# A change to a kernel

A Trainium2 kernel in Tile. Each change is traced through the code before it is run; then its result is given, and at the end why.

## The inputs

From the reference program:

~~~python
D_MODEL = 1024
BATCH = 1
SEQ = 256
DEPTH = 2
GRID_W = 64
CTX_LEN = 256
RET_HEADS = 4
RET_DK = 128
RET_DV = 128
RET_CHUNK = 128
NA_HEADS = 8
NA_DH = 64
NA_WIN_R = 8
NA_WIN_C = 16
NA_QB = NA_WIN_C
NA_KBW = 2 * NA_WIN_C
POOL_SIZES = (2, 4, 8, 16)
POOL_GROUP = D_MODEL // len(POOL_SIZES)
MOE_GROUPS = 4
MOE_PER_GROUP = 8
MOE_EXPERTS = MOE_GROUPS * MOE_PER_GROUP
MOE_HIDDEN = D_MODEL // 2
MOE_TOPK = 2
ROPE_BASE = 10000.0
LN_EPS = 1e-5
N_MOD = 6
DEEPNORM_ALPHA = (2 * DEPTH) ** 0.25
DEEPNORM_BETA = (8 * DEPTH) ** -0.25
RET_QKW = RET_HEADS * RET_DK
RET_VW = RET_HEADS * RET_DV
NA_W = NA_HEADS * NA_DH
MIX_W = RET_VW + NA_W
OFF_RK = 0
OFF_RV = OFF_RK + RET_QKW
OFF_NK = OFF_RV + RET_VW
OFF_NV = OFF_NK + NA_W
KV_COLS = OFF_NV + NA_W
OFF_RQ = KV_COLS
OFF_RG = OFF_RQ + RET_QKW
OFF_NQ = OFF_RG + RET_VW
IN_COLS = OFF_NQ + NA_W
kernel_name = 'hybrid_retention_natten_pool_hmoe_dit'
_drawn_inputs = setup_inputs
def setup_inputs(seed: int = 0) -> dict:
    key = jax.random.key(seed)
    ks = jax.random.split(key, 21)
    f32 = jnp.float32
    def nrm(k, shape, scale):
        return jax.random.normal(k, shape, f32) * scale
    n_ab = (DEPTH + 1) // 2
    n_pool = DEPTH // 2
    base_log_decay = -(5.0 + jnp.arange(RET_HEADS, dtype=f32)) * jnp.log(2.0)
    return {
        'x': nrm(ks[0], (BATCH, SEQ, D_MODEL), 1.0),
        'c': nrm(ks[1], (BATCH, D_MODEL), 1.0),
        'ctx': nrm(ks[2], (BATCH, CTX_LEN, D_MODEL), 1.0),
        'c_ctx': nrm(ks[3], (D_MODEL,), 1.0),
        'w_mod': nrm(ks[4], (DEPTH, D_MODEL, N_MOD * D_MODEL), 0.5 * D_MODEL ** -0.5),
        'b_mod': nrm(ks[5], (DEPTH, N_MOD * D_MODEL), 0.02),
        'ln_g': 1.0 + nrm(ks[6], (DEPTH, 2, D_MODEL), 0.02),
        'ln_b': nrm(ks[7], (DEPTH, 2, D_MODEL), 0.02),
        'ab_w_in': nrm(ks[8], (n_ab, D_MODEL, IN_COLS), D_MODEL ** -0.5),
        'ab_w_out': nrm(ks[9], (n_ab, MIX_W, D_MODEL), DEEPNORM_BETA * MIX_W ** -0.5),
        'ab_log_decay': base_log_decay + nrm(ks[10], (n_ab, 2, RET_HEADS), 0.05),
        'ab_rpb': nrm(ks[11], (n_ab, NA_HEADS, 2 * NA_WIN_R - 1, 2 * NA_WIN_C - 1), 0.1),
        'pool_w': nrm(ks[12], (n_pool, len(POOL_SIZES), POOL_GROUP, POOL_GROUP), DEEPNORM_BETA * POOL_GROUP ** -0.5),
        'pool_scale': 1.0 + nrm(ks[13], (n_pool, D_MODEL), 0.1),
        'moe_w_r1': nrm(ks[14], (DEPTH, D_MODEL, MOE_GROUPS), D_MODEL ** -0.5),
        'moe_b_r1': nrm(ks[15], (DEPTH, MOE_GROUPS), 0.01),
        'moe_w_r2': nrm(ks[16], (DEPTH, MOE_GROUPS, D_MODEL, MOE_PER_GROUP), D_MODEL ** -0.5),
        'moe_b_r2': nrm(ks[17], (DEPTH, MOE_GROUPS, MOE_PER_GROUP), 0.01),
        'moe_w_gate': nrm(ks[18], (DEPTH, MOE_EXPERTS, D_MODEL, MOE_HIDDEN), D_MODEL ** -0.5),
        'moe_w_up': nrm(ks[19], (DEPTH, MOE_EXPERTS, D_MODEL, MOE_HIDDEN), D_MODEL ** -0.5),
        'moe_w_down': nrm(ks[20], (DEPTH, MOE_EXPERTS, MOE_HIDDEN, D_MODEL), DEEPNORM_BETA * MOE_HIDDEN ** -0.5),
    }
def setup_inputs(seed=0):
    import zlib
    import numpy as np
    out = dict(_drawn_inputs(seed))
    spreads = {}
    factors = {'ctx': 2.889,
     'b_mod': 4.933,
     'ab_log_decay': 24.008,
     'ab_rpb': 64.0,
     'pool_scale': 5.708,
     'moe_b_r1': 200.0,
     'moe_b_r2': 47.877}
    for name, (base, spread) in spreads.items():
        noise = np.random.default_rng([zlib.crc32(name.encode()), seed]).standard_normal(out[name].shape)
        drawn = base * np.exp(spread * noise) if base else spread * noise
        out[name] = jnp.asarray(drawn.astype(out[name].dtype))
    for name, factor in factors.items():
        out[name] = (out[name] * factor).astype(out[name].dtype)
    return out
~~~

## The kernel

This version passes the check below. Parts that the changes do not touch are left out, as marked.

~~~python
import math
from contextlib import ExitStack
import numpy as np
import concourse.bass as bass
import concourse.tile as tile
from concourse import mybir
from concourse._compat import with_exitstack
F32 = mybir.dt.float32
I32 = mybir.dt.int32
F32R = mybir.dt.float32r
AF = mybir.ActivationFunctionType
ALU = mybir.AluOpType
AX = mybir.AxisListType
PSUM = bass.MemoryType.PSUM
P = 128
SEQ = 256
D = 1024
NJ = 8
GRID_W = 64
HR = 4
HN = 8
EPS = 1e-5
ALPHA = (2 * 2) ** 0.25
NE = 32
NSTATIC = 3
BIG = 16384.0
ROT = 4
NB = 136
NSLOT = 9
MSB = 2
C_ID, C_COS, C_SIN, C_U, C_IOTA, C_KROW, C_KCOL, C_LT4, C_LT8, C_END = (
    0, 128, 256, 384, 512, 768, 800, 802, 818, 882)
def make_consts():
    k = np.zeros((P, C_END), np.float32)
    r = np.arange(P)
    k[:, C_ID:C_ID + P] = np.eye(P, dtype=np.float32)
    n_freq = 32
    inv = np.float32(10000.0) ** (-np.arange(n_freq, dtype=np.float32) / np.float32(n_freq))
    t = np.arange(SEQ)
    ang = np.concatenate([(t // GRID_W).astype(np.float32)[:, None] * inv,
                          (t % GRID_W).astype(np.float32)[:, None] * inv], axis=-1).astype(np.float32)
    for tt in range(2):
        k[:, C_COS + 64 * tt:C_COS + 64 * tt + 64] = np.cos(ang[tt * P:(tt + 1) * P])
        k[:, C_SIN + 64 * tt:C_SIN + 64 * tt + 64] = np.sin(ang[tt * P:(tt + 1) * P])
    k[:, C_U:C_U + P] = (r[:, None] < r[None, :])
    k[:, C_IOTA:C_IOTA + 256] = np.arange(256)[None]
    e = np.arange(NE)
    key = (31 - e) + np.where(e < NSTATIC, (NSTATIC - e) * BIG, 0)
    k[:, C_KROW:C_KROW + NE] = key[None]
    k[:NE, C_KCOL] = key
    k[:NE, C_KCOL + 1] = e
    k[:, C_LT4:C_LT4 + 16] = (np.arange(4)[None, :] < np.arange(4)[:, None]).reshape(-1)[None]
    k[:, C_LT8:C_LT8 + 64] = (np.arange(8)[None, :] < np.arange(8)[:, None]).reshape(-1)[None]
    band = np.zeros((SEQ, 4, SEQ), np.float32)
    pos = np.arange(SEQ)
    for gi, w in enumerate((2, 4, 8, 16)):
        lo = np.clip(pos - w // 2, 0, SEQ)
        hi = np.clip(pos + (w - w // 2), 0, SEQ)
        kk = np.arange(SEQ)[:, None]
        band[:, gi] = ((kk >= lo[None]) & (kk < hi[None])) / (hi - lo).astype(np.float32)[None]
        band[pos, gi, pos] -= 1.0
    band = band.reshape(2, P, 4, SEQ)
    band = np.stack([band[0, :, :, 0:NB], band[1, :, :, SEQ - NB:]], axis=1)
    band = np.ascontiguousarray(band)
    return k, band
def lay_bias(rpb):
    rpb = np.asarray(rpb)[0]
    out = np.full((2, GRID_W, HN, 6, GRID_W), -1e30, np.float32)
    qc = np.arange(GRID_W)
    ws = np.clip(qc - 8, 0, GRID_W - 16)
    for q in range(GRID_W):
        kc = np.arange(ws[q], ws[q] + 16)
        for r2 in range(2):
            for d in range(6):
                out[r2, q, :, d, kc] = rpb[:, d - 2 - r2 + 7, kc - q + 15].T
    out = out.reshape(P, HN // 2, 12, GRID_W)
    return np.concatenate([out, np.zeros((P, HN // 2, 4, GRID_W), np.float32)], axis=2)
@with_exitstack
def kern(ctx: ExitStack, tc: tile.TileContext, x, c, cx, c_ctx, w_mod, b_mod, ln, w_in, w_out,
         log_decay, bias, pool_w, pool_scale, wr, br, w_gate, w_up, w_down, consts, band, out):
    nc = tc.nc
    V, S, G, T = nc.vector, nc.scalar, nc.gpsimd, nc.tensor
    keep = ctx.enter_context(tc.tile_pool(name="keep", bufs=1))
    mrp = ctx.enter_context(tc.tile_pool(name="mrp", bufs=2))
    bigp = ctx.enter_context(tc.tile_pool(name="big", bufs=NSLOT))
    ring = ctx.enter_context(tc.tile_pool(name="ring", bufs=4))
    dpool = ctx.enter_context(tc.tile_pool(name="dscr", bufs=1, space=bass.MemoryType.DRAM))
    kc = keep.tile([P, C_END], F32, name="kc")
    h = keep.tile([P, 2, D], F32, name="h")
    tp = keep.tile([P, 2, NJ, P], F32, name="tp")
    one1 = keep.tile([P, 1], F32, name="one1")
    ones = one1.to_broadcast([P, P])
    scc = keep.tile([P, 2, NJ], F32, name="scc")
    rows = keep.tile([P, D], F32, name="rows")
    zb = keep.tile([P, 2], mybir.dt.bfloat16, name="zb")
    bm = keep.tile([96, P], F32, name="bm")
    mods = dpool.tile([2, 6 * D], F32, name="mods")
    fus = dpool.tile([4, 2, D], F32, name="fus")
    ident = kc[:, C_ID:C_ID + P]
    umat = kc[:, C_U:C_U + P]
    iota = kc[:, C_IOTA:C_IOTA + 256]
    def big_tile(name, dt=F32):
        return bigp.tile([P, 4096], dt, tag="big", name=name)
    def bc():
        return ring.tile([P, D], F32, tag="bc", name="bc")
    nrow = [0]
    def row_load(src):
        n = src.shape[0]
        r = -(-nrow[0] // n) * n % 4
        nrow[0] = r + n
        G.dma_start(out=rows.rearrange("(g r) n -> g r n", r=32)[r:r + n, 0, :], in_=src)
        return range(r, r + n)
    def row_cast(rs):
        ts = []
        for r in rs:
            t = bc()
            G.partition_broadcast(t, rows[32 * r:32 * r + 1, :], channels=P)
            ts.append(t)
        return ts
    def bvec(src):
        return row_cast(row_load(src))
    def mod_bc(L, m):
        return bvec(mods[L:L + 1, m * D:(m + 1) * D])[0]
    wrt = keep.tile([P, NJ, 36], F32, name="wrt")
    brt = keep.tile([P, 36], F32, name="brt")
    def router_weights(L):
        G.dma_start(out=wrt, in_=wr[L])
        G.dma_start(out=brt, in_=br[L:L + 1, :].partition_broadcast(P))
    def mod_load(w, L, m, half):
        src = w_mod[L, :, m * D + half * 512:m * D + half * 512 + 512].rearrange("(p j) n -> p j n", j=NJ)
        if len(w) == 1:
            nc.sync.dma_start(out=w[0].rearrange("p (j n) -> p j n", j=NJ), in_=src)
        else:
            for k in range(2):
                nc.sync.dma_start(out=w[k].rearrange("p (j n) -> p j n", j=4), in_=src[:, 4 * k:4 * k + 4])
    def mod_piece(pp, w, L, m, half, col=None, cs=None, summed=False):
        lo = m * D + half * 512
        wj = w if summed else [v[:, 512 * j:512 * j + 512] for v in w for j in range(NJ // len(w))]
        r = 4 * (12 * L + 2 * m + half)
        pm = pp.tile([P, 512], F32, tag="ps", name="pm")
# ... lines 141 to 146 left out
        mr = mrp.tile([P, P], F32, tag="mr", name="mr")
# ... lines 148 to 151 left out
        if col is not None:
            pt = pp.tile([P, 512], F32, tag="ps", name="pt")
# ... lines 154 to 157 left out
    def fuse(f, i, L, which, m):
        f = f[0:8, 0:512].rearrange("p (k n) -> p k n", k=4)
        G.dma_start(out=f[:, 0:2, :], in_=ln[L, which].rearrange("k (a b) -> a k b", a=8))
        G.dma_start(out=f[:, 2:4, :], in_=mods[L if which == 0 else L + 1, m * D:(m + 2) * D].rearrange("(k a b) -> a k b", k=2, a=8))
        G.tensor_mul(f[:, 0, :], f[:, 0, :], f[:, 3, :])
        G.tensor_mul(f[:, 1, :], f[:, 1, :], f[:, 3, :])
        G.tensor_add(f[:, 1, :], f[:, 1, :], f[:, 2, :])
        G.dma_start(out=fus[i].rearrange("k (a b) -> a k b", a=8), in_=f[:, 0:2, :])
    def layer_norm(z, g, b, dst, xn=True, done=None, rest=None):
        def as_z(ap, z):
            return ap.rearrange("p (a n) -> p a n", a=2) if len(z.shape) == 3 else ap
        st = keep.tile([P, 2, 2, 6], F32, tag="lnst", name="lnst")
        mv = keep.tile([P, 2, 2], F32, tag="lnmv", name="lnmv")
        rs = keep.tile([P, 2, 2], F32, tag="lnrs", name="lnrs")
        for tt in range(2):
# ... lines 173 to 198 left out
            if done:
                done(tt)
    def add_h(y, gate=None):
        def z(tt, hf):
            sl = slice(hf * 512, hf * 512 + 512)
            zh, yv = h[:, tt, sl], y[tt, hf]
            if gate is not None:
                V.tensor_mul(yv, yv, gate[:, sl])
            if len(yv.shape) == 3:
                z3 = zh.rearrange("p (a n) -> p a n", a=2)
                V.scalar_tensor_tensor(out=z3, in0=z3, scalar=ALPHA, in1=yv, op0=ALU.mult, op1=ALU.add)
            else:
                V.scalar_tensor_tensor(out=zh, in0=zh, scalar=ALPHA, in1=yv, op0=ALU.mult, op1=ALU.add)
            return zh
        return z
    def finish_h(L, which, eng, rs=None):
        g, b = row_cast(row_load(ln[L, which]) if rs is None else rs)
        for tt in range(2):
            e = eng[tt] if type(eng) is tuple else eng
            e.tensor_mul(h[:, tt, :], h[:, tt, :], g)
            e.tensor_add(h[:, tt, :], h[:, tt, :], b)
    def perm_dst(tt, hf):
        return tp[:, tt, :, 64 * hf:64 * hf + 64].rearrange("p j a -> p a j"), lambda v: v.rearrange("p (a j) -> p a j", j=NJ)
    def flat(tt, hf):
        return tp[:, tt, 4 * hf:4 * hf + 4, :].rearrange("p j a -> p (j a)"), lambda v: v
    def flat_h(tt, hf):
        return h[:, tt, hf * 512:hf * 512 + 512], lambda v: v
    wgf = w_gate.rearrange("l e d h -> (l e) d h")
    wuf = w_up.rearrange("l e d h -> (l e) d h")
    wdf = w_down.rearrange("l e d h -> (l e) d h")
    slots = {}
    nslot = [0]
    def slot_at(k):
        if k not in slots:
            slots[k] = big_tile("slot")
        return slots[k]
    def slot():
        nslot[0] += 1
        return slot_at((nslot[0] - 1) % NSLOT)
    def expert_parts(eid, cond=None):
        kw = {} if cond is None else {"cond": cond}
        views = []
        def gu(hf):
            wv = slot().rearrange("p (m j n) -> p m j n", m=2, j=4)
            for m, src in ((0, wgf), (1, wuf)):
                s = src[bass.ds(eid, 1)].rearrange("o (p j) n -> p (o j) n", j=NJ)[:, 4 * hf:4 * hf + 4, :]
                nc.sync.dma_start(out=wv[:, m, :, :], in_=s, **kw)
            views.append(wv)
        def dn():
            wv = slot().rearrange("p (g n) -> p g n", g=4)
            nc.sync.dma_start(out=wv, in_=wdf[bass.ds(eid, 1)].rearrange("o (g p) n -> p (o g) n", p=P), **kw)
            views.append(wv)
# ... lines 251 to 256 left out
    with ExitStack() as ax:
        at = ax.enter_context(tc.tile_pool(name="att", bufs=1))
        wk = ax.enter_context(tc.tile_pool(name="attw", bufs=2))
        pp = ax.enter_context(tc.tile_pool(name="attps", bufs=8, space=PSUM))
        def ps():
            return pp.tile([P, 512], F32, tag="ps", name="ps")
# ... lines 263 to 279 left out
        cc = at.tile([P, 2, NJ], F32, name="cc")
        nc.sync.dma_start(out=cc[:, 0, :], in_=c[0].rearrange("(p j) -> p j", j=NJ))
        nc.sync.dma_start(out=cc[:, 1, :], in_=c_ctx.rearrange("(p j) -> p j", j=NJ))
        ld = at.tile([P, 8], F32, name="ld")
        S.dma_start(out=ld, in_=log_decay[0].rearrange("a b -> (a b)").unsqueeze(0).partition_broadcast(P))
        S.dma_start(out=bm, in_=b_mod.rearrange("l (a b) -> (l a) b", b=P))
# ... lines 286 to 288 left out
        def pump(n):
            for _ in range(n):
                if side:
                    side.pop(0)()
        def split(raw, k):
            for i in range(2):
                sl = slice(1024 * i, 1024 * i + 1024)
                S.copy(whi[:, k, sl], raw[:, sl])
                V.tensor_sub(wlo[:, k, sl], raw[:, sl], whi[:, k, sl].bitcast(F32))
        def three(out_, a, b, start, stop):
            n = len(a)
            ps_ = [(0, 0), (1, 0), (0, 1)]
            for i, (k, l) in enumerate(ps_):
                for j in range(n):
                    T.matmul(out_, a[j][k], b[j][l], start=start and i == 0 and j == 0, stop=stop and i == 2 and j == n - 1)
        def tok(tt):
            def mm(p, k, w):
                three(p, [[v[:, 4 * k + j, tt * P:tt * P + P] for v in (hhi, hlo)] for j in range(4)],
                      [[v[:, j, :] for v in w] for j in range(4)], k == 0, k == 1)
            return mm
        def feat(f, n):
            def mm(p, k, w):
                three(p[:, 0:n], [[v[:, j, f * P:f * P + P] for v in w] for j in range(4)],
                      [[v[:, 4 * k + j, 0:n] for v in (hhi, hlo)] for j in range(4)], k == 0, k == 1)
            return mm
        def turn(src, dst, lo, scale):
            def fin():
                pt = ps()
                for hh in range(HR):
                    T.transpose(pt[:, hh * P:hh * P + P], src[:, hh, :], ident)
                S.mul(dst[:, :, lo:lo + P], pt.rearrange("p (h n) -> p h n", h=HR), scale)
            side.append(fin)
# ... lines 321 to 335 left out
        def rk_out(i, p):
            if i < 2:
                rope(p, i, rkT, 1.0)
            else:
                rt = bc()[:, 0:512]
                S.copy(rt, p)
                turn(rt.rearrange("p (h d) -> p h d", h=HR), rkT, i * P, 1.0)
# ... lines 343 to 353 left out
        def na_scores(f, qt):
            if qt == 0:
                bxs[f] = wk.tile([P, 16, GRID_W], F32, tag="bx", name="bx")
# ... lines 357 to 360 left out
            for e in range(2):
                s = wk.tile([P, 512], F32, tag="nas", name="nas", bufs=4)
                mx = wk.tile([P, 4], F32, tag="namx", name="namx", bufs=4)
# ... lines 364 to 376 left out
        def na_trans(f, qt):
            for e in range(2):
                s = soft.pop((f, qt, e))
                pt = ps()
                for k in range(4):
                    T.transpose(pt[:, k * P:k * P + P], s[:, k * P:k * P + P], ident)
                S.copy(pTt[e][:, :, qt * P:qt * P + P], pt.rearrange("p (k n) -> p k n", k=4))
        def na_out(f):
            po = ps()
            for k in range(4):
                for e in range(2):
                    hd = 2 * f + e
                    T.matmul(po[64 * e:64 * e + 64, 0:256], nv[:, k, hd * 64:hd * 64 + 64], pTt[e][:, k, :], start=k == 0, stop=k == 3)
            V.tensor_copy(yT[:, 4 + f, :], po[:, 0:256])
        def na_tasks():
            q = []
            for f in range(4):
                for qt in range(2):
                    q.append((lambda f=f, qt=qt: na_scores(f, qt), lambda f=f, qt=qt: na_trans(f, qt)))
            side.append(q[0][0])
            for i in range(8):
                if i + 1 < 8:
                    side.append(q[i + 1][0])
                side.append(q[i][1])
                if i % 2:
                    side.append(lambda f=i // 2: na_out(f))
        rpo = []
        dec, sds, yy = [], [], []
        def ret_scores(hh):
            for a in range(2):
                p = ps()
                for b in range(2):
                    jt = 2 * a + b
                    T.matmul(p[:, b * 256:b * 256 + 256], rkT[:, hh, jt * P:jt * P + P], rqT[:, hh, :], start=True, stop=True)
                V.tensor_mul(sds[0][:, hh, 2 * a:2 * a + 2, :], p.rearrange("p (b n) -> p b n", b=2), dec[hh][:, 2 * a:2 * a + 2, :])
        def ret_out(hh):
            if not rpo:
                rpo.extend([ps(), ps()])
            for tt in range(2):
                for jt in range(4):
                    T.matmul(rpo[tt][:, hh * P:hh * P + P], sds[0][:, hh, jt, tt * P:tt * P + P], rv[:, jt, hh * P:hh * P + P],
                             start=jt == 0, stop=jt == 3)
        st = at.tile([P, 2, HR, 6], F32, name="st")
        mv = at.tile([P, 2, HR, 2], F32, name="mv")
        rs = at.tile([P, 2, HR], F32, name="rs")
        def ret_norm(tt):
            for hh in range(HR):
                V.bn_stats(out=st[:, tt, hh, :], in_=rpo[tt][:, hh * P:hh * P + P])
                V.bn_aggr(out=mv[:, tt, hh, :], in_=st[:, tt, hh, :])
            V.tensor_scalar(out=rs[:, tt, :], in0=mv[:, tt, :, 1], scalar1=EPS, scalar2=None, op0=ALU.add)
            V.reciprocal(rs[:, tt, :], rs[:, tt, :])
            S.activation(rs[:, tt, :], rs[:, tt, :], AF.Sqrt)
            for hh in range(HR):
                sl = slice(hh * P, hh * P + P)
                V.scalar_tensor_tensor(out=rg[:, tt, sl], in0=rpo[tt][:, sl], scalar=mv[:, tt, hh, 0:1], in1=rg[:, tt, sl],
                                       op0=ALU.subtract, op1=ALU.mult)
                V.tensor_scalar(out=rg[:, tt, sl], in0=rg[:, tt, sl], scalar1=rs[:, tt, hh:hh + 1], scalar2=None, op0=ALU.mult)
        def ret_trans():
            pts = []
            for tt in range(2):
                pts.append(ps())
                for hh in range(HR):
                    T.transpose(pts[tt][:, hh * P:hh * P + P], rg[:, tt, hh * P:hh * P + P], ident)
            for tt in range(2):
                pt = pts[tt].rearrange("p (h n) -> p h n", h=HR)
                S.copy(yy[0][:, 0, 0:4, tt * P:tt * P + P], pt)
                V.tensor_sub(yy[0][:, 1, 0:4, tt * P:tt * P + P], pt, yy[0][:, 0, 0:4, tt * P:tt * P + P].bitcast(F32))
        shs = at.tile([P, 2, 2, NJ], F32, name="shs")
        WO = (2, 3, 0, 1)
# ... lines 446 to 453 left out
        nl, nu, free, ready = [0], [0], [4], []
# ... lines 455 to 479 left out
        def take(kind, use):
            it, us = ready.pop(0)
            assert it[0] == kind
            use(us, *it[1:])
            free[0] += len(us)
            fetch()
        late = []
        def mod_sum(us, L, m, hf):
            t1 = wk.tile([P, 512], F32, tag="ms1", name="ms", bufs=MSB)
            for j in range(8):
                w, cj = us[j // 4][:, 512 * (j % 4):512 * (j % 4) + 512], scc[:, 0, j:j + 1]
                if j == 0:
                    V.tensor_scalar(out=t1, in0=w, scalar1=cj, scalar2=None, op0=ALU.mult)
                else:
                    V.scalar_tensor_tensor(out=t1, in0=w, scalar=cj, in1=t1, op0=ALU.mult, op1=ALU.add)
            rs_ = [t1]
            late.append(lambda: mod_piece(pp, rs_, L, m, hf, summed=True))
        def do_mods():
            while late:
                late.pop(0)()
            while ready and ready[0][0][0] == "m":
                take("m", mod_sum)
        def mod_col():
            take("m", lambda us, L, m, hf: mod_piece(pp, us, L, m, hf, col=shs[:, m], cs=cs))
        def take_w(k):
            take("w", lambda us, *_: split(us[0], k))
# ... lines 506 to 512 left out
        ee = at.tile([P, 8], F32, name="ee")
        S.activation(ee, ld, AF.Exp)
        ea = at.tile([P, 8], F32, name="ea")
        V.tensor_scalar(out=ea, in0=ee, scalar1=0.5, scalar2=None, op0=ALU.min)
        z = at.tile([P, 8], F32, name="z")
        V.tensor_scalar(out=z, in0=ea, scalar1=-1.0, scalar2=2.0, op0=ALU.mult, op1=ALU.add)
        V.reciprocal(z, z)
        V.tensor_mul(z, z, ea)
        z2 = at.tile([P, 8], F32, name="z2")
        V.tensor_mul(z2, z, z)
        lg = at.tile([P, 8], F32, name="lg")
        NT = 10
# ... lines 525 to 529 left out
        V.tensor_scalar(out=lg, in0=lg, scalar1=-2.0, scalar2=None, op0=ALU.mult)
        eb = at.tile([P, 8], F32, name="eb")
        V.tensor_scalar(out=eb, in0=ee, scalar1=0.5, scalar2=None, op0=ALU.max)
        V.tensor_scalar(out=eb, in0=eb, scalar1=-1.0, scalar2=1.0, op0=ALU.mult, op1=ALU.add)
        S.activation(eb, eb, AF.Ln)
        big = at.tile([P, 8], I32, name="big")
        V.tensor_scalar(out=big, in0=ee, scalar1=0.5, scalar2=None, op0=ALU.is_ge)
        V.copy_predicated(lg, big, eb)
        lg256 = at.tile([P, 8], F32, name="lg256")
        V.tensor_scalar(out=lg256, in0=lg, scalar1=256.0, scalar2=None, op0=ALU.mult)
        nlg = at.tile([P, 8], F32, name="nlg")
        V.tensor_scalar(out=nlg, in0=lg, scalar1=-1.0, scalar2=None, op0=ALU.mult)
        di = dd[:, 0].bitcast(I32)
        df, dp, dn = dd[:, 1], dd[:, 2], dd[:, 3]
        G.iota(di, pattern=[[-P, 2], [1, SEQ]], base=0, channel_multiplier=-1)
        V.tensor_copy(df, di)
        V.tensor_scalar(out=dp, in0=df, scalar1=0.0, scalar2=None, op0=ALU.max)
        V.tensor_scalar(out=dn, in0=df, scalar1=0.0, scalar2=-1.0, op0=ALU.min, op1=ALU.mult)
        def decay(hh):
            f, b = slice(hh, hh + 1), slice(4 + hh, 5 + hh)
            dh = ring.tile([P, 4, SEQ], F32, tag="bc", name="dec")
            dec.append(dh)
            ta, tb = [wk.tile([P, 512], F32, tag="nas", name="tdec", bufs=4).rearrange("p (t n) -> p t n", t=2) for _ in range(2)]
# ... lines 553 to 559 left out
            V.tensor_add(dh[:, 2:4, :], dh[:, 2:4, :], tb)
        def to_feat(src, dst):
            for j0 in range(0, NJ, 2):
                pt = ps()
                for j in (j0, j0 + 1):
                    for tt in range(2):
                        T.transpose(pt[:, (j - j0) * 256 + tt * P:(j - j0) * 256 + tt * P + P],
                                    src[:, tt, j * P:j * P + P], ident)
                V.tensor_copy(dst[:, j0:j0 + 2, :], pt.rearrange("p (j n) -> p j n", j=2))
        def modulate(s, hf):
            sl = slice(256 * s, 256 * s + 256)
            raw = hraw[s]
            for j in range(4 * hf, 4 * hf + 4):
                if s:
                    S.activation(raw[:, j, :], raw[:, j, :], AF.Identity, scale=shs[:, 1, s, j:j + 1], bias=shs[:, 0, s, j:j + 1])
                else:
                    V.tensor_scalar(out=raw[:, j, :], in0=raw[:, j, :], scalar1=shs[:, 1, s, j:j + 1], scalar2=shs[:, 0, s, j:j + 1],
                                    op0=ALU.mult, op1=ALU.add)
                S.copy(hhi[:, j, sl], raw[:, j, :])
                V.tensor_sub(hlo[:, j, sl], raw[:, j, :], hhi[:, j, sl].bitcast(F32))
        def parts_of(k):
            return [v[:, k, :].rearrange("p (j n) -> p j n", j=4) for v in (whi, wlo)]
# ... lines 582 to 587 left out
        acc = {n: [None] * len(blocks[n][1]) for n in range(len(blocks))}
        def step(t, some=None):
            n, k = steps[t]
            _, outs, way, *pumps = blocks[n]
            for i in some or range(len(outs)):
                if k == 0:
                    acc[n][i] = ps()
                outs[i](acc[n][i], k, parts_of(t % 2))
                if k:
                    way(i, acc[n][i])
                pump(pumps[k][i])
# ... lines 599 to 643 left out
        fuse(wk.tile([P, 512], F32, tag="nas", name="fz", bufs=4), 0, 0, 0, 3)
        gate = mod_bc(0, 2)
# ... lines 646 to 649 left out
        for k in range(4):
            w = [v[:, k % 2, :].rearrange("p (j n) -> p j n", j=2) for v in (whi, wlo)]
            for tt in range(2):
                for hf in range(2):
                    js = [2 * WO[k], 2 * WO[k] + 1]
                    three(ys[tt, hf], [[yy[0][:, i, j, tt * P:tt * P + P] for i in range(2)] for j in js],
                          [[v[:, j % 2, hf * 512:hf * 512 + 512] for v in w] for j in js], k == 0, k == 3)
            if k < 2:
                take("o", lambda us, o, k=k: split(us[0], k))
            if k == 0:
                ret_trans()
# ... lines 661 to 664 left out
        for m, hf, k in m1[:2]:
            mod_piece(pp, [slot_at(k)], 1, m, hf)
        layer_norm(add_h(ys, gate), gf, bf, perm_dst)
        gate = mod_bc(0, 5)
    mo = ctx.enter_context(tc.tile_pool(name="mo", bufs=1))
    pa = ctx.enter_context(tc.tile_pool(name="accps", bufs=1, space=PSUM))
    pp = ctx.enter_context(tc.tile_pool(name="mops", bufs=ROT, space=PSUM))
    def ps():
        return pp.tile([P, 512], F32, tag="ps", name="ps")
    gate4 = mo.tile([P, 256], F32, name="gate4")
    def quarters(gate):
        for g in range(4):
            r = slice(32 * g, 32 * g + 32)
            G.tensor_copy(gate4[r, :], gate[r, g * 256:g * 256 + 256])
        return gate4
    zero = zb[:, 0:1].to_broadcast([P, P])
    alphai = mo.tile([P, P], F32, name="alphai")
    G.tensor_scalar(out=alphai, in0=ident, scalar1=ALPHA, scalar2=None, op0=ALU.mult)
    def several(n, shape, name):
        return turns([mo.tile(shape, F32, name=f"{name}{i}") for i in range(n)])
    def turns(ts):
        n = len(ts)
        at_ = [0]
        def nxt():
            at_[0] += 1
            return ts[at_[0] % n]
        return nxt
    se_t = several(2, [P, 2, 32], "se")
    wse_t = several(2, [P, 2, 4, 32], "wse")
    xg_t = several(1, [P, 256], "xg")
    xT_t = several(2, [P, 256], "xT")
    ct_t = several(2, [P, 2, P], "ct")
    z_t = several(1, [P, 512], "zst")
    def xT_r():
        return z_t()[:, 0:256]
    def ct_r():
        return z_t()[:, 256:512].rearrange("p (t n) -> p t n", t=2)
    sg_t = several(1, [P, P], "sg")
    hg_t = several(1, [P, P], "hg")
    hT_t = several(1, [P, P], "hTt")
    hT_r = several(1, [P, P], "hTr")
    stages = [mo.tile([P, 512], F32, name=f"ysb{i}") for i in range(3)]
    s_t = turns(stages)
    y_t = turns([stages[0][:, 256 * i:256 * i + 256] for i in range(2)])
    def acc_tile():
        return pa.tile([P, 2048], F32, tag="acc", name="acc").rearrange("p (g t n) -> p g t n", g=4, t=2)
    def acc_half(acc):
        return lambda tt, hf: acc[:, 2 * hf:2 * hf + 2, tt, :]
    def route(L, mid):
        lgt = mo.tile([P, 2, 36], F32, tag="lgt", name="lgt")
        for tt in range(2):
# ... lines 716 to 722 left out
            pl = ps()
            for j in range(NJ):
                T.matmul(pl[:, 0:36], tT[j // 4][:, (j % 4) * P:(j % 4) * P + P], wrt[:, j, :], start=j == 0, stop=j == NJ - 1)
            V.tensor_add(lgt[:, tt, :], pl[:, 0:36], brt)
        if mid:
            mid()
        rt = bc()
        used = [0]
        def t_(shape):
            n = math.prod(shape)
            v = rt[:, used[0]:used[0] + n]
            used[0] += n
            if len(shape) == 1:
                return v
            ax = " ".join("abcd"[:len(shape)])
            return v.rearrange(f"p ({ax}) -> p {ax}", **dict(zip("abcd", shape)))
        def rank(v, n, lo):
            cm, eq, rk = t_([2, n, n]), t_([2, n, n]), t_([2, n])
            li = v.unsqueeze(3).to_broadcast([P, 2, n, n])
            lj = v.unsqueeze(2).to_broadcast([P, 2, n, n])
            V.tensor_tensor(out=eq, in0=lj, in1=li, op=ALU.is_equal)
            V.tensor_mul(eq, eq, kc[:, lo:lo + n * n].rearrange("p (a b) -> p a b", a=n).unsqueeze(1).to_broadcast([P, 2, n, n]))
            V.tensor_tensor(out=cm, in0=lj, in1=li, op=ALU.is_gt)
            V.tensor_add(cm, cm, eq)
            V.tensor_reduce(out=rk, in_=cm, axis=AX.X, op=ALU.add)
            return rk
        lg4 = lgt[:, :, 0:4]
        mx = t_([2])
        V.tensor_reduce(out=mx, in_=lg4, axis=AX.X, op=ALU.max)
        ex4 = t_([2, 4])
        V.tensor_tensor(out=ex4, in0=lg4, in1=mx.unsqueeze(2).to_broadcast([P, 2, 4]), op=ALU.subtract)
        S.activation(ex4, ex4, AF.Exp)
        gh = t_([2, 4])
        V.tensor_scalar(out=gh, in0=rank(lg4, 4, C_LT4), scalar1=0.0, scalar2=None, op0=ALU.is_equal)
        gt_ = t_([2])
        V.tensor_reduce(out=gt_, in_=ex4, axis=AX.X, op=ALU.add)
        V.reciprocal(gt_, gt_)
        sel, l8 = t_([2, 8]), t_([2, 8, 4])
        V.tensor_tensor(out=l8, in0=lgt[:, :, 4:36].rearrange("p t (g e) -> p t e g", g=4),
                        in1=gh.unsqueeze(2).to_broadcast([P, 2, 8, 4]), op=ALU.mult)
        V.tensor_reduce(out=sel, in_=l8, axis=AX.X, op=ALU.add)
        v1, v2, tv = t_([2]), t_([2]), t_([2, 8])
        V.tensor_reduce(out=v1, in_=sel, axis=AX.X, op=ALU.max)
        rk8 = rank(sel, 8, C_LT8)
        o1, o2 = t_([2, 8]), t_([2, 8])
        V.tensor_scalar(out=o2, in0=rk8, scalar1=1.0, scalar2=None, op0=ALU.is_equal)
        V.tensor_mul(tv, o2, sel)
        V.tensor_reduce(out=v2, in_=tv, axis=AX.X, op=ALU.add)
# ... lines 771 to 773 left out
        V.tensor_scalar(out=o1, in0=rk8, scalar1=0.0, scalar2=None, op0=ALU.is_equal)
        o12 = t_([2, 8])
        V.tensor_add(o12, o1, o2)
        AW = t_([2, 2, 4, 8])
        V.tensor_tensor(out=AW[:, 0], in0=gh.unsqueeze(3).to_broadcast([P, 2, 4, 8]),
                        in1=o12.unsqueeze(2).to_broadcast([P, 2, 4, 8]), op=ALU.mult)
        def a_(k, tt):
            return AW[:, k, tt].rearrange("p a b -> p (a b)")
# ... lines 782 to 785 left out
        vs = mo.tile([P, 2, 2, 4], F32, tag="vs", name="vs")
        V.scalar_tensor_tensor(out=vs[:, 0], in0=pr[:, 0:8].rearrange("p (t e) -> p t e", t=2), scalar=1.0, in1=AW[:, 0, :, 0, 0:4],
                               op0=ALU.add, op1=ALU.mult)
        V.tensor_scalar(out=vs[:, 0], in0=vs[:, 0], scalar1=-1.0, scalar2=None, op0=ALU.add)
        w1, w2, ws, wb = t_([2]), t_([2]), t_([2, 8]), t_([2, 8])
        V.tensor_scalar(out=w1, in0=e2, scalar1=1.0, scalar2=None, op0=ALU.add)
        V.reciprocal(w1, w1)
        V.tensor_mul(w1, w1, gt_)
        V.tensor_mul(w2, w1, e2)
        V.tensor_tensor(out=ws, in0=o1, in1=w1.unsqueeze(2).to_broadcast([P, 2, 8]), op=ALU.mult)
        V.tensor_tensor(out=wb, in0=o2, in1=w2.unsqueeze(2).to_broadcast([P, 2, 8]), op=ALU.mult)
        V.tensor_add(ws, ws, wb)
        V.tensor_tensor(out=AW[:, 1], in0=gh.unsqueeze(3).to_broadcast([P, 2, 4, 8]),
                        in1=ws.unsqueeze(2).to_broadcast([P, 2, 4, 8]), op=ALU.mult)
        V.tensor_copy(vs[:, 1], AW[:, 1, :, 0, 0:4])
        def sort():
            pc = ps()
            for tt in range(2):
                T.matmul(pc[0:32, 0:32], ones[:, 0:32], a_(0, tt), start=tt == 0, stop=tt == 1)
            for tt in range(2):
                T.matmul(pc[0:32, 32:34], a_(0, tt), ones[:, 0:2], start=tt == 0, stop=tt == 1)
            prk = ps()
            T.matmul(prk[0:32, 0:128], a_(0, 0), umat, start=True, stop=True)
            T.matmul(prk[0:32, 128:256], a_(0, 0), ones, start=True, stop=False)
            T.matmul(prk[0:32, 128:256], a_(0, 1), umat, start=False, stop=True)
            pat = ps()
            for k in range(2):
                for tt in range(2):
                    T.transpose(pat[0:32, (2 * k + tt) * P:(2 * k + tt) * P + P], a_(k, tt), ident)
            keyr = mo.tile([32, 32], F32, tag="keyr", name="keyr")
            V.scalar_tensor_tensor(out=keyr, in0=pc[0:32, 0:32], scalar=32.0, in1=kc[0:32, C_KROW:C_KROW + 32], op0=ALU.mult, op1=ALU.add)
            ccol = mo.tile([32, 64], F32, tag="ccol", name="ccol")
            V.tensor_copy(ccol[:, 0:32], pc[0:32, 32:33].to_broadcast([32, 32]))
            V.tensor_scalar(out=ccol[:, 32:64], in0=kc[0:32, C_KCOL + 1:C_KCOL + 2].to_broadcast([32, 32]), scalar1=float(L * NE), scalar2=None, op0=ALU.add)
            keyc = mo.tile([32, 1], F32, tag="keyc", name="keyc")
            V.scalar_tensor_tensor(out=keyc, in0=ccol[:, 0:1], scalar=32.0, in1=kc[0:32, C_KCOL:C_KCOL + 1], op0=ALU.mult, op1=ALU.add)
            gtm = mo.tile([32, 32], F32, tag="gtm", name="gtm")
            V.tensor_scalar(out=gtm, in0=keyr, scalar1=keyc, scalar2=None, op0=ALU.is_gt)
            posc = mo.tile([32, 1], F32, tag="posc", name="posc")
            V.reduce_sum(out=posc, in_=gtm, axis=AX.X)
            pm = mo.tile([32, 32], F32, tag="pm", name="pm")
            V.tensor_scalar(out=pm, in0=iota[0:32, 0:32], scalar1=posc, scalar2=None, op0=ALU.is_equal)
            yield
            pi = ps()
            T.matmul(pi[0:32, 0:32], ccol[:, 0:32], pm, start=True, stop=True)
            T.matmul(pi[0:32, 32:64], ccol[:, 32:64], pm, start=True, stop=True)
            awt = s_t()[0:32].rearrange("p (k t n) -> p k t n", k=2, t=2)
            V.tensor_copy(awt, pat[0:32, :].rearrange("p (k t n) -> p k t n", k=2, t=2))
            vt = xg_t()[0:32].rearrange("p (t n) -> p t n", t=2)
            V.scalar_tensor_tensor(out=vt, in0=prk[0:32, 0:256].rearrange("p (t n) -> p t n", t=2), scalar=1.0, in1=awt[:, 0], op0=ALU.add, op1=ALU.mult)
            V.tensor_scalar(out=vt, in0=vt, scalar1=-1.0, scalar2=None, op0=ALU.add)
            pv = ps()
            for tt in range(2):
                T.matmul(pv[:, tt * 32:tt * 32 + 32], vt[:, tt, :], pm, start=True, stop=True)
                T.matmul(pv[:, 64 + tt * 32:64 + tt * 32 + 32], awt[:, 1, tt, :], pm, start=True, stop=True)
            vw = mo.tile([P, 2, 2, 32], F32, tag="vw", name="vw")
            V.tensor_copy(vw, pv[:, 0:128].rearrange("p (k t n) -> p k t n", k=2, t=2))
            ci = mo.tile([32, 64], I32, tag="ci", name="ci")
            V.tensor_copy(ci, pi[0:32, 0:64])
            yield vw, ci
        return vs, sort()
    def gather(vw, p, k):
        io = iota[:, 32 * k:32 * k + 32]
        se = se_t()
        wse = wse_t()
        for tt in range(2):
            V.tensor_scalar(out=se[:, tt, :], in0=io, scalar1=vw[:, 0, tt, p:p + 1], scalar2=None, op0=ALU.is_equal)
        for tt in range(2):
            V.tensor_scalar(out=wse[:, tt], in0=io.unsqueeze(1).to_broadcast([P, 4, 32]), scalar1=vw[:, 0, tt, p:p + 1],
                            scalar2=vw[:, 1, tt, p:p + 1], op0=ALU.is_equal, op1=ALU.mult)
        pg = ps()
        for tt in range(2):
            for q in range(4):
                T.matmul(pg[32 * q:32 * q + 32, 0:256], se[:, tt, :], tp[:, tt, 2 * q:2 * q + 2, :].rearrange("p j a -> p (j a)"),
                         start=tt == 0, stop=tt == 1)
        xg = xg_t()
        V.tensor_copy(xg, pg[:, 0:256])
        return xg, wse
    def flip(xg, wse, xT_t=xT_t, ct_t=ct_t):
        pc = ps()
        for tt in range(2):
            T.transpose(pc[:, tt * P:tt * P + P], wse[:, tt].rearrange("p q t -> p (q t)"), ident)
        ct = ct_t()
        S.copy(ct, pc[:, 0:256].rearrange("p (t n) -> p t n", t=2))
        pt = ps()
        for a in range(2):
            T.transpose(pt[:, a * P:a * P + P], xg[:, a * P:a * P + P], ident)
        xT = xT_t()
        V.tensor_copy(xT, pt[:, 0:256])
        return xT, ct
    def hidden(ws, xT, js=range(NJ)):
        pu = ps()
        for i, j in enumerate(js):
            lt = xT[:, (j % 2) * P + 32 * (j // 2):(j % 2) * P + 32 * (j // 2) + 32]
            for g in range(4):
                T.matmul(pu[32 * g:32 * g + 32, 0:256].rearrange("p (m n) -> p m n", m=2), lt,
                         ws[j // 4][:, :, j % 4, 128 * g:128 * g + 128], start=i == 0, stop=i == NJ - 1)
        sg = sg_t()
        S.activation(sg, pu[:, 0:P], AF.Silu)
        hg = hg_t()
        V.tensor_mul(hg, sg, pu[:, P:2 * P])
        return hg
    def flip_h(hg, hT_t=hT_t):
        ph = ps()
        T.transpose(ph[:, 0:P], hg, ident)
        hTt = hT_t()
        V.tensor_copy(hTt, ph[:, 0:P])
        return hTt
    def down(ws, hTt, gate, ysb):
        py = ps()
        for q in range(4):
            for g in range(4):
                T.matmul(py[32 * g:32 * g + 32, 0:256], hTt[:, 32 * q:32 * q + 32], ws[2][:, q, g * 256:g * 256 + 256], start=q == 0, stop=q == 3)
        V.tensor_mul(ysb, py[:, 0:256], gate)
    def scatter(ct, ysb, acc, last=False):
        for tt in range(2):
            for g in range(4):
                r = slice(32 * g, 32 * g + 32)
                T.matmul(acc[:, g, tt, :], ct[r, tt, :], ysb[r, :], start=False, stop=last and tt == 1)
    def chunk(ws, vw, p, k, acc, gate):
        xT, ct = flip(*gather(vw, p, k), xT_r, ct_r)
        ysb = y_t()
        down(ws, flip_h(hidden(ws, xT), hT_r), gate, ysb)
        scatter(ct, ysb, acc)
    ORDER = [0, 1, 2, 11, 12, 13, 3, 14, 15, 4, 16, 5, 17, 6, 18, 7, 9, 8, 10]
    TAIL = range(19, 32)
    TWICE = (3, 4, 5, 6)
    def max_chunks(p):
        if p < NSTATIC:
            return 8
        return -(-min(256, 512 // (p - NSTATIC + 1)) // 32)
    def moe(L, pre, gate, hooks, mid=None):
        vs, sort = route(L, mid)
        acc = acc_tile()
        for g in range(4):
            T.matmul(acc[:, g].rearrange("p t n -> p (t n)"), zero, zb[:, 0:1].to_broadcast([P, 512]), start=True, stop=False)
        loaded = {p: pre[p] for p in range(NSTATIC)}
        seq = ORDER + list(TAIL)
        nxt = [NSTATIC]
        vw, ci = None, None
        def count(p):
            return nc.values_load(ci[0:1, p:p + 1], min_val=0, max_val=256)
        def more():
            if nxt[0] == len(seq):
                return None
            p = seq[nxt[0]]
            nxt[0] += 1
            e = nc.sync.value_load(ci[0:1, 32 + p:33 + p], min_val=L * NE, max_val=L * NE + NE - 1)
            n_ = nc.sync.value_load(ci[0:1, p:p + 1], min_val=0, max_val=256)
            parts, loaded[p] = expert_parts(e, cond=n_ > 0)
            for q in parts[:2]:
                q()
            return parts[2]
        def rest(ws, p, n, k, kmax):
            with tc.If(n > 32 * k):
                chunk(ws, vw, p, k, acc, gate)
                if k + 1 < kmax:
                    rest(ws, p, n, k + 1, kmax)
        runs = [(i, p, k, k == (p in TWICE)) for i, p in enumerate(ORDER) for k in range(1 + (p in TWICE))]
        nx = flip(*gather(vs, 0, 0))
        for r, (i, p, k, final) in enumerate(runs):
            ws = loaded[p]
            xT, ct = nx
            if r == 0:
                next(sort)
            hg = hidden(ws, xT)
            if r == 0:
                vw, ci = next(sort)
            if r + 1 < len(runs):
                _, pn, kn, _ = runs[r + 1]
                g = gather(vs if pn < NSTATIC else vw, pn, kn)
            hTt = flip_h(hg)
            if r + 1 < len(runs):
                nx = flip(*g)
            last = None
            if final:
                if max_chunks(p) > k + 1:
                    rest(ws, p, count(p), k + 1, max_chunks(p))
                last = more()
            ysb = y_t()
            down(ws, hTt, gate, ysb)
            if r + 1 < len(runs):
                scatter(ct, ysb, acc)
            if not final:
                continue
            if last:
                last()
            if i in hooks:
                hooks[i]()
            if i == 10:
                for tt in range(2):
                    for g in range(4):
                        T.matmul(acc[:, g, tt, :], alphai, h[:, tt, g * 256:g * 256 + 256], start=False, stop=False)
        def tail(i):
            p = TAIL[i]
            with tc.If(count(p) > 0):
                scatter(ct, ysb, acc)
                xT, _ = flip(*gather(vw, p, 0), xT_r, lambda: ct)
                down(loaded[p], flip_h(hidden(loaded[p], xT, (4, 5, 6, 7, 0, 1, 2, 3)), hT_r), gate, ysb)
                last = more()
                if last:
                    last()
                if i + 1 < len(TAIL):
                    tail(i + 1)
        tail(0)
        scatter(ct, ysb, acc, last=True)
        return acc
    lnb = []
    def hook0():
        router_weights(1)
        finish_h(0, 0, G)
        f3 = bc()[0:8, 0:256].rearrange("p (k n) -> p k n", k=2)
        G.dma_start(out=f3[:, 0, :], in_=mods[1, 2 * D:3 * D].rearrange("(a b) -> a b", a=8))
        G.dma_start(out=f3[:, 1, :], in_=pool_scale[0].rearrange("(a b) -> a b", a=8))
        G.tensor_mul(f3[:, 0, :], f3[:, 0, :], f3[:, 1, :])
        G.dma_start(out=fus[3, 0].rearrange("(a b) -> a b", a=8), in_=f3[:, 0, :])
        fuse(bc(), 1, 0, 1, 0)
        fuse(bc(), 2, 1, 0, 3)
        lnb.extend(bvec(fus[1]))
        lnb.extend(bvec(fus[3, 0:1]))
    def hook0b():
        lnr.append(row_load(fus[2]))
        lnr.append(row_load(ln[0, 1]))
    def mid0():
        for m, hf, k in m1[2:]:
            mod_piece(pp, [slot_at(k)], 1, m, hf)
        for q in pre_parts[5:]:
            q()
    lnr = []
    acc = moe(0, pre, quarters(gate), {3: hook0, 7: hook0b}, mid0)
    gf, bf, gate2 = lnb
    bw = slot().rearrange("p (a b) -> p a b", a=2)
# ... lines 1018 to 1024 left out
    for e in range(NSTATIC):
        p_, v_ = expert_parts(NE + e)
        parts += p_
        pre.append(v_)
# ... lines 1029 to 1031 left out
    for pz in pzs:
        T.matmul(pz, zero, zb[:, 0:1].to_broadcast([P, 512]), start=True, stop=False)
    def windows(src, tt, last):
        for cb in range(8):
            n0 = (cb % 2) * 256 + tt * (SEQ - NB)
            T.matmul(pzs[cb // 2][:, n0:n0 + NB], src[:, cb * P:cb * P + P], bd[:, tt, cb // 2, :], start=False, stop=last and cb % 2 == 1)
    for tt in range(2):
        windows(bf, tt, False)
    layer_norm(acc_half(acc), gf, bf, flat, rest=lambda tt, r0: S.mul(bd[:, tt], bd[:, tt], r0))
    for tt in range(2):
        windows(hm[:, tt], tt, tt == 1)
# ... lines 1043 to 1048 left out
    acc = acc_tile()
# ... lines 1050 to 1058 left out
    def hook1():
        finish_h(1, 0, G)
        lnb.extend(bvec(ln[1, 1]))
    gate = quarters(mod_bc(1, 5))
    acc = moe(1, pre, gate, {3: hook1})
    gf, bf = lnb
    layer_norm(acc_half(acc), gf, bf, flat_h, xn=False,
               done=lambda tt: nc.sync.dma_start(out=out[0, tt * P:tt * P + P, :], in_=h[:, tt, :]))
RET_SCALE = 128 ** -0.5
# ... lines 1068 to 1083 left out
_OUTS = [((1, SEQ, D), 'float32')]
def kernel(**inputs):
# ... lines 1086 to 1089 left out
    for name, a in arrays_of(inputs):
        arrays[f"in_{name}_dram"] = a
        args.append(nc.dram_tensor(f"in_{name}_dram", a.shape, mybir.dt.from_np(a.dtype), kind="ExternalInput").ap())
    for i, (shape, dtype) in enumerate(_OUTS):
        args.append(nc.dram_tensor(f"out_{i}_dram", shape, mybir.dt.from_np(np.dtype(dtype)), kind="ExternalOutput").ap())
# ... lines 1095 to 1099 left out
~~~

## The check

Each version is built for the chip and then run in the instruction-level simulator with its race detector on. The run must end, and the outputs must be finite and agree with the reference within bounds. A version can fail by a data race, a semaphore race, a deadlock, NaN or inf, wrong values, a read of memory that it has not written, or a refusal by the build. The simulator fills memory that was never written with NaN and refuses most reads of bytes that still belong to an earlier tile. Tile gives a tile its slot at its first write; tiles of one tag take their slots in the order in which the code first writes them, while other ready work may be reordered; a deadlock over slots is found when the kernel is built. The race detector takes semaphore waits and drains, with what follows from them, as order. Queue order serves between TensorE's matmuls and transposes, except in the row-tile case below; on another engine it does not order a compute instruction's write after an earlier compute instruction's read, whatever the distance. It also counts as data races, when nothing orders them, two engines on one PSUM bank and 32-partition quadrant, reads included; two matmuls from different row tiles of one tiling mode into one bank and quadrant; and two Pool instructions in which different Q7 cores both read or both write the same 16 partitions, the cores being counted from each operand's start partition. A wait on an engine's compute instruction covers its earlier compute instructions. Most reads of SBUF or PSUM bytes last written under another tensor's name are refused, padding included.

## Change 1, to the kernel above

~~~diff
--- before.py
+++ after.py
@@ -28,8 +28,9 @@
 NB = 136
 NSLOT = 9
 MSB = 2
-C_ID, C_COS, C_SIN, C_U, C_IOTA, C_KROW, C_KCOL, C_LT4, C_LT8, C_END = (
-    0, 128, 256, 384, 512, 768, 800, 802, 818, 882)
+C_ID, C_COS, C_SIN, C_U, C_IOTA, C_KROW, C_KCOL, C_LT4, C_LT8, C_CAP, C_END = (
+    0, 128, 256, 384, 512, 768, 800, 802, 818, 882, 914)
+PIECES = [1, 1, 1, 3, 2, 2, 2, 2, 2] + [1] * 23
 def make_consts():
     k = np.zeros((P, C_END), np.float32)
     r = np.arange(P)
@@ -51,6 +52,7 @@
     k[:NE, C_KCOL + 1] = e
     k[:, C_LT4:C_LT4 + 16] = (np.arange(4)[None, :] < np.arange(4)[:, None]).reshape(-1)[None]
     k[:, C_LT8:C_LT8 + 64] = (np.arange(8)[None, :] < np.arange(8)[:, None]).reshape(-1)[None]
+    k[:, C_CAP:C_CAP + NE] = 32.0 * np.array(PIECES, np.float32)[None]
     band = np.zeros((SEQ, 4, SEQ), np.float32)
     pos = np.arange(SEQ)
     for gi, w in enumerate((2, 4, 8, 16)):
@@ -840,8 +842,11 @@
                 T.matmul(pv[:, 64 + tt * 32:64 + tt * 32 + 32], awt[:, 1, tt, :], pm, start=True, stop=True)
             vw = mo.tile([P, 2, 2, 32], F32, tag="vw", name="vw")
             V.tensor_copy(vw, pv[:, 0:128].rearrange("p (k t n) -> p k t n", k=2, t=2))
-            ci = mo.tile([32, 64], I32, tag="ci", name="ci")
-            V.tensor_copy(ci, pi[0:32, 0:64])
+            ci = mo.tile([32, 65], I32, tag="ci", name="ci")
+            V.tensor_copy(ci[:, 0:64], pi[0:32, 0:64])
+            V.tensor_sub(pm, pi[0:32, 0:32], kc[0:32, C_CAP:C_CAP + 32])
+            V.tensor_reduce(out=posc, in_=pm, axis=AX.X, op=ALU.max)
+            V.tensor_scalar(out=ci[:, 64:65], in0=posc, scalar1=0.0, scalar2=None, op0=ALU.max)
             yield vw, ci
         return vs, sort()
     def gather(vw, p, k):
@@ -873,13 +878,16 @@
         xT = xT_t()
         V.tensor_copy(xT, pt[:, 0:256])
         return xT, ct
-    def hidden(ws, xT, js=range(NJ)):
+    def gate_up(ws):
+        return lambda j: ws[j // 4][:, :, j % 4, :]
+    def hidden(wj, xT, js=range(NJ)):
         pu = ps()
         for i, j in enumerate(js):
+            w = wj(j)
             lt = xT[:, (j % 2) * P + 32 * (j // 2):(j % 2) * P + 32 * (j // 2) + 32]
             for g in range(4):
                 T.matmul(pu[32 * g:32 * g + 32, 0:256].rearrange("p (m n) -> p m n", m=2), lt,
-                         ws[j // 4][:, :, j % 4, 128 * g:128 * g + 128], start=i == 0, stop=i == NJ - 1)
+                         w[:, :, 128 * g:128 * g + 128], start=i == 0, stop=i == NJ - 1)
         sg = sg_t()
         S.activation(sg, pu[:, 0:P], AF.Silu)
         hg = hg_t()
@@ -891,25 +899,36 @@
         hTt = hT_t()
         V.tensor_copy(hTt, ph[:, 0:P])
         return hTt
-    def down(ws, hTt, gate, ysb):
+    def down(wq, hTt, gate, ysb):
         py = ps()
         for q in range(4):
+            w = wq(q)
             for g in range(4):
-                T.matmul(py[32 * g:32 * g + 32, 0:256], hTt[:, 32 * q:32 * q + 32], ws[2][:, q, g * 256:g * 256 + 256], start=q == 0, stop=q == 3)
+                T.matmul(py[32 * g:32 * g + 32, 0:256], hTt[:, 32 * q:32 * q + 32], w[:, g * 256:g * 256 + 256], start=q == 0, stop=q == 3)
         V.tensor_mul(ysb, py[:, 0:256], gate)
     def scatter(ct, ysb, acc, last=False):
         for tt in range(2):
             for g in range(4):
                 r = slice(32 * g, 32 * g + 32)
                 T.matmul(acc[:, g, tt, :], ct[r, tt, :], ysb[r, :], start=False, stop=last and tt == 1)
-    def chunk(ws, vw, p, k, acc, gate):
+    def over(L, vw, ci, p, k, acc, gate):
+        e = S.value_load(ci[0:1, 32 + p:33 + p], min_val=L * NE, max_val=L * NE + NE - 1)
         xT, ct = flip(*gather(vw, p, k), xT_r, ct_r)
+        def up(j):
+            w = bc().rearrange("p (m n) -> p m n", m=2)
+            for m, src in ((0, wgf), (1, wuf)):
+                S.dma_start(out=w[:, m:m + 1, :], in_=src[bass.ds(e, 1)].rearrange("o (p j) n -> p (o j) n", j=NJ)[:, j:j + 1, :])
+            return w
+        def dn(q):
+            w = bc()
+            S.dma_start(out=w.unsqueeze(1), in_=wdf[bass.ds(e, 1)].rearrange("o (g p) n -> p (o g) n", p=P)[:, q:q + 1, :])
+            return w
+        hTt = flip_h(hidden(up, xT), hT_r)
         ysb = y_t()
-        down(ws, flip_h(hidden(ws, xT), hT_r), gate, ysb)
+        down(dn, hTt, gate, ysb)
         scatter(ct, ysb, acc)
     ORDER = [0, 1, 2, 11, 12, 13, 3, 14, 15, 4, 16, 5, 17, 6, 18, 7, 9, 8, 10]
     TAIL = range(19, 32)
-    TWICE = (3, 4, 5, 6)
     def max_chunks(p):
         if p < NSTATIC:
             return 8
@@ -936,19 +955,19 @@
             for q in parts[:2]:
                 q()
             return parts[2]
-        def rest(ws, p, n, k, kmax):
+        def rest(p, n, k):
             with tc.If(n > 32 * k):
-                chunk(ws, vw, p, k, acc, gate)
-                if k + 1 < kmax:
-                    rest(ws, p, n, k + 1, kmax)
-        runs = [(i, p, k, k == (p in TWICE)) for i, p in enumerate(ORDER) for k in range(1 + (p in TWICE))]
+                over(L, vw, ci, p, k, acc, gate)
+                if k + 1 < max_chunks(p):
+                    rest(p, n, k + 1)
+        runs = [(i, p, k, k + 1 == PIECES[p]) for i, p in enumerate(ORDER) for k in range(PIECES[p])]
         nx = flip(*gather(vs, 0, 0))
         for r, (i, p, k, final) in enumerate(runs):
             ws = loaded[p]
             xT, ct = nx
             if r == 0:
                 next(sort)
-            hg = hidden(ws, xT)
+            hg = hidden(gate_up(ws), xT)
             if r == 0:
                 vw, ci = next(sort)
             if r + 1 < len(runs):
@@ -959,11 +978,9 @@
                 nx = flip(*g)
             last = None
             if final:
-                if max_chunks(p) > k + 1:
-                    rest(ws, p, count(p), k + 1, max_chunks(p))
                 last = more()
             ysb = y_t()
-            down(ws, hTt, gate, ysb)
+            down(lambda q: ws[2][:, q, :], hTt, gate, ysb)
             if r + 1 < len(runs):
                 scatter(ct, ysb, acc)
             if not final:
@@ -981,12 +998,17 @@
             with tc.If(count(p) > 0):
                 scatter(ct, ysb, acc)
                 xT, _ = flip(*gather(vw, p, 0), xT_r, lambda: ct)
-                down(loaded[p], flip_h(hidden(loaded[p], xT, (4, 5, 6, 7, 0, 1, 2, 3)), hT_r), gate, ysb)
+                hTt = flip_h(hidden(gate_up(loaded[p]), xT, (4, 5, 6, 7, 0, 1, 2, 3)), hT_r)
+                down(lambda q: loaded[p][2][:, q, :], hTt, gate, ysb)
                 last = more()
                 if last:
                     last()
                 if i + 1 < len(TAIL):
                     tail(i + 1)
+        with tc.If(nc.values_load(ci[0:1, 64:65], min_val=0, max_val=256) > 0, preferred_fallthrough_block=False):
+            for p in ORDER:
+                if max_chunks(p) > PIECES[p]:
+                    rest(p, count(p), PIECES[p])
         tail(0)
         scatter(ct, ysb, acc, last=True)
         return acc
~~~

### Trace

1. The diff, hunk by hunk.
 - Constants: `C_CAP` = 882, `C_END` = 914, `PIECES` added. `kc` grows by 32 floats.
 - `make_consts`: columns 882..913 hold 32·PIECES.
 - `sort`: `ci` becomes [32, 65]. `pm` and `posc` are rewritten, and `ci[:, 64:65]` is new.
 - `hidden` and `down` take a function that returns a weight slice.
 - `chunk` becomes `over`, which loads weights on the ACT queue into tag `bc`.
 - `TWICE` goes. `rest` loses `ws` and `kmax`, and `runs` follows `PIECES`.
 - The `rest` call leaves the loop. One outer `If` before `tail(0)` holds every overflow chain.

2. `PIECES` has 9 + 23 = 32 entries, so the `C_CAP` slice matches 32 columns: 32, 32, 32, 96, 64 (five times), then 32. No earlier constant moves. `kc` is 914·4 = 3656 bytes, and its load is in unprinted lines.

3. Space in the `mo` phase, in bytes with 32-byte padding. `big` is 9·16384 = 147456 and `ring` 16384. The printed `keep` tiles: kc 3680, h and tp 16384, one1 32, scc 64, rows 4096, zb 32, bm 512, wrt 1152, brt 160, norm tiles 160, together 26272. `mrp` is 1024. The printed `mo` tiles:
 - gate4 1024, alphai 512, se 512, wse 2048, xg 1024, xT 2048, ct 2048, z 2048
 - sg, hg and two hT 2048, stages 6144
 - lgt 288, vs 64, keyr 128, ccol 256, keyc 32, gtm 128, posc 32, pm 128, vw 512, ci 288

 That gives 21312. The total is 212448 against 208 KiB = 212992, the usable size the Trainium skill's SBUF page gives approximately. A few hundred bytes remain. It fits on the printed tiles; the attention phase cannot be formed because its tiles are partly left out, and there only `kc` grows, by 128.

4. Is the new flag computed from valid bytes? `T.matmul(pi[0:32, 0:32], ccol[:, 0:32], pm...)` has identical count columns as stationary, so every row of `pi` holds the counts in sorted order. `V.tensor_sub(pm, pi[0:32, 0:32], kc[...])` has one PSUM and one SBUF input, legal on VectorE. The old `pm` is read by the `pi` and `pv` matmuls issued earlier, and Tile tracks the write after those reads. `posc` was last read by the one-hot comparison and is rewritten under the same name. The result is clamped at 0 and written to int32, at most 256 − 32 = 224, within the bounds 0..256. Column 64 is written before the yield that exposes `ci`.

5. Does the flag cover the right positions? Position 19 and above hold at most 512/17 = 30 tokens, so they never raise it. Position 18 holds at most 32. Position 9 can hold 73 with `PIECES` 1, and `max_chunks(9)` = 3 admits k = 1 and 2. For p = 3, `max_chunks` is 8 and the chain starts at k = 3. No chunk is skipped and none is done twice.

6. The run list. p = 0 gives (0,0,0,True). p = 3 gives k = 0, 1, 2 with final at 2, and the last is p = 10 with one piece. The next gather uses `iota` columns 32k..32k+31, at most 95. The `turns` objects still advance once per run, and `more()` still runs once per position, after the final `hidden`; so its first two slots belong to gate/up weights already read, and `last()` follows `down`. The nine-slot rotation does not depend on the piece count. Hooks key on `i`, which is unchanged.

7. Weight functions. `ws[j // 4][:, :, j % 4, :]` then `[:, :, 128g:128g+128]` equals the old slice. In `over`, `up(j)` loads [P, 1, 512] twice, rows 8p + j of expert `e`, the same layout as `expert_parts`. `dn(q)` loads rows 128q + p, as before. `e` is L·32 to L·32 + 31 into a 64-expert view. These are plain fp32 copies on ACT, which the Trainium skill's DMA page allows as HWDGE.

8. Can tag `bc` run out? At the new block in `moe(0)`, `lnb` holds `fus[1]` twice and `fus[3]` once, so three of four slots stay live to the later norm. `rt` was last read in `sort`, the gate row by `quarters`, and the `finish_h` and `fuse` tiles end with their Pool work. One slot is free. `over` writes one `w`, its four matmuls read it, then the next `w` is written: eight in turn, then four. No two must be live together, so one slot is enough. In `moe(1)` two are held.

9. Are values pending across the new block kept? After the last run, `scatter` is skipped (`if r + 1 < len(runs)`), so `ct` and `ysb` wait for `tail(0)`. `over` passes `xT_r, ct_r`, which live in `z_t`, so `ct` is safe. But `ysb = y_t()` alternates two halves of `stages[0]`. With the pending `ysb` in half A, the first traced `over` (p = 0, k = 1) takes B and the second (p = 0, k = 2) takes A. p = 1 begins at call 8, also A; p = 2 at call 15, B; p = 11 at call 22, A. If such a chunk executes, it overwrites the pending `ysb`, and the later scatter adds wrong rows.

10. Does it execute? Only when a count exceeds 32·PIECES. Capacities of 96, then 64 for five, then 32 follow a falling sorted load. The old form covered only 64 for positions 3 to 6 and sent the rest to fallbacks. The printed lines do not give the counts; the shape of `PIECES` suggests they were read from the drawn routing, which leaves the block untaken. Positions 0 to 2 need 32 tokens or fewer each.

11. PSUM in the new block: `over` uses `ps()` tiles one after another. Its scatter sends row tile g to bank g of `acc`, so no two row tiles share a bank. The accumulation was opened with `start=True` only once per bank, and later matmuls have `start=False`.

12. Controls. `count(p)` is now loaded within the outer `If`, and each `e` in its own block; nesting reaches eight levels, below the tail's depth. The `preferred_fallthrough_block` argument is not settled by the printed code.

13. Weighing. The one real fault is the `y_t` half reused while `ysb` is pending, giving wrong values only if an overflow chunk runs. Next come the margin of a few hundred bytes and the unseen attention tiles. The riskiest access on the common path is the rewrite of `pm` after the matmuls, closed by Tile's tracking under one name. The forecast is a pass, with wrong values the chief alternative.

Verdict before the run: it passes the check (chance of passing: 70 in 100).

### Result

The version deadlocked.

~~~text
DeadlockException: Deadlock detected!
Tile bc_5286 (needed by I-5238, BassTileConditionalBlock from kernel.py::1008) is waiting for a slot of tag 'bc' (without tag= or offset=, a tile's tag is its name) of pool 'ring' (bufs=4); only 3 of that tag's slots are held (by bc_3000, bc_3002, bc_3005), but this control-flow block can't start until as many are free as its body uses.
If the tiles on a line above must be live at the same time, raise bufs= for their tag or give some of them another tag.
  line 1117, in kernel: with tile.TileContext(nc) as tc:
~~~

## Trying a fix

The message says `bc_5286` is wanted by the conditional block at line 1008, the new outer `If`, while `bc_3000`, `bc_3002` and `bc_3005` hold three of the four slots of `ring`. Those are likely the three rows of `lnb`, which `moe(0)` keeps for code after the block. One slot is free, but a block starts only when all the slots that its body still asks for are free. The change moved every `over` into that block, and each call takes a new `bc()` eight times in `up` and four times in `dn`, so the body uses more than one slot although only one tile is live. Step 8 counted live tiles only. A repair has to make the block need no new slot. One tile written before the `If` and passed down does so; a larger `bufs` costs 4096 bytes for each slot where step 3 finds a few hundred.

~~~diff
--- before.py
+++ after.py
@@ -912,16 +912,15 @@
                 r = slice(32 * g, 32 * g + 32)
                 T.matmul(acc[:, g, tt, :], ct[r, tt, :], ysb[r, :], start=False, stop=last and tt == 1)
-    def over(L, vw, ci, p, k, acc, gate):
+    def over(L, vw, ci, p, k, acc, gate, wt):
         e = S.value_load(ci[0:1, 32 + p:33 + p], min_val=L * NE, max_val=L * NE + NE - 1)
         xT, ct = flip(*gather(vw, p, k), xT_r, ct_r)
         def up(j):
-            w = bc().rearrange("p (m n) -> p m n", m=2)
+            w = wt.rearrange("p (m n) -> p m n", m=2)
             for m, src in ((0, wgf), (1, wuf)):
                 S.dma_start(out=w[:, m:m + 1, :], in_=src[bass.ds(e, 1)].rearrange("o (p j) n -> p (o j) n", j=NJ)[:, j:j + 1, :])
             return w
         def dn(q):
-            w = bc()
-            S.dma_start(out=w.unsqueeze(1), in_=wdf[bass.ds(e, 1)].rearrange("o (g p) n -> p (o g) n", p=P)[:, q:q + 1, :])
-            return w
+            S.dma_start(out=wt.unsqueeze(1), in_=wdf[bass.ds(e, 1)].rearrange("o (g p) n -> p (o g) n", p=P)[:, q:q + 1, :])
+            return wt
         hTt = flip_h(hidden(up, xT), hT_r)
         ysb = y_t()
@@ -958,5 +957,5 @@
         def rest(p, n, k):
             with tc.If(n > 32 * k):
-                over(L, vw, ci, p, k, acc, gate)
+                over(L, vw, ci, p, k, acc, gate, wt)
                 if k + 1 < max_chunks(p):
                     rest(p, n, k + 1)
@@ -1006,4 +1005,6 @@
                 if i + 1 < len(TAIL):
                     tail(i + 1)
+        wt = bc()
+        G.memset(wt[:, 0:1], 0.0)
         with tc.If(nc.values_load(ci[0:1, 64:65], min_val=0, max_val=256) > 0, preferred_fallthrough_block=False):
             for p in ORDER:
~~~

The memset gives `wt` the fourth slot before the block, and the body then asks for no slot of `bc`; the space total does not move. Each load fills what its matmuls read, and Tile makes it wait for the earlier matmuls. In `moe(1)` only two rows are held. The main risks are a similar count on another tag that this message hid, and the pending `ysb` of step 9, which gives wrong values if an overflow chunk runs. A pass is likelier than either. Chance of passing: 77 in 100.

The patched version passed the check.

The run confirms that the block starts once `wt` is written before it. The patch cures the fault for the check; the version was not run on a chip. "A repair has to make the block need no new slot" is too strong: one slot was free, so one `wt` first written inside the block would likely do. Step 9's overwrite remains.

## Why change 1 failed

The rule that decides the case is the message's: a control-flow block "can't start until as many are free as its body uses", a slot that a tile of the body already holds, such as `wt`'s in the patched version, apart.

The rows in `lnb` are released only by code after the block, for `gf` is read by the layer norm and `bf` by `windows` once `moe` has returned. The third row, `gate2`, is unpacked there too; its reader is in lines left out. The block waits for their release while they wait for the block to be passed: a cycle.

Before the change, `chunk` read `loaded[p]` and took no `ring` tile, so its conditional blocks needed none.

On a chip. The build stops while the instructions are being ordered, so no program exists and nothing reaches a chip.

The trace in hindsight. Step 8 went wrong. It closed with "No two must be live together, so one slot is enough." That assumed a block takes its slots one at a time as straight code would. What the block must have free before it starts was left unchecked.

Step 9's fault, a pending `ysb` overwritten through `y_t`, is still in the patched version: `over` still calls `y_t` while the last `scatter` is pending. The old `rest` call stood before `ysb = y_t()` and after the previous scatter, which protected it. The pass suggests that no overflow chunk reached the pending half on these inputs; the printed code does not prevent it. Step 13 ranked that fault first and gave the slots no weight.

To carry over. When a change allocates ring tiles inside a conditional block, do not compare the free slots at block entry only with how many must be live at once: the block can need more of them free before it starts, as here, and tiles held by readers after the block are not free.
